# A change to a kernel

A Trainium2 kernel in raw Bass for eight cores. Each change is traced through the code before it is run; then its result is given, and at the end why.

## The inputs

From the reference program:

~~~python
D_MODEL = 1024
BATCH = 8
SEQ = 8192
DEPTH = 1
HEAD_DIM = 64
N_Q_HEADS = 8
N_KV_HEADS = 2
GQA_GROUP = N_Q_HEADS // N_KV_HEADS
D_ATTN = N_Q_HEADS * HEAD_DIM
D_KV = N_KV_HEADS * HEAD_DIM
D_CONV = D_MODEL - D_ATTN
D_MIX = D_ATTN + D_CONV
D_IN = D_ATTN + 2 * D_KV + 3 * D_CONV
WINDOW = 128
BLOCK = 128
CONV_WIDTH = 3
D_FF = 2816
ROPE_THETA = 10000.0
EPS = 1e-6
N_MOD = 6
def setup_inputs(seed: int = 0) -> dict:
    key = jax.random.key(seed)
    ks = jax.random.split(key, 20)
    f32 = jnp.float32
    nrm = lambda k, shape, scale: (jax.random.normal(k, shape, f32) * scale)
    gain = lambda k, shape: 1.0 + 0.05 * jax.random.normal(k, shape, f32)
    L = DEPTH
    return {
        "x": jax.random.normal(ks[0], (BATCH, SEQ, D_MODEL), f32),
        "c": jax.random.normal(ks[1], (BATCH, D_MODEL), f32),
        "positions": jnp.arange(SEQ, dtype=jnp.int32)[None, :]
                     + jax.random.randint(ks[2], (BATCH, 1), 0, 4096, dtype=jnp.int32),
        "ada_w": nrm(ks[3], (L, D_MODEL, N_MOD * D_MODEL), 0.5 * D_MODEL ** -0.5),
        "ada_b": nrm(ks[4], (L, N_MOD * D_MODEL), 0.02),
        "norm1_g": gain(ks[5], (L, D_MODEL)),
        "w_in": nrm(ks[6], (L, D_MODEL, D_IN), D_MODEL ** -0.5),
        "b_in": nrm(ks[7], (L, D_IN), 0.02),
        "conv_w": nrm(ks[8], (L, CONV_WIDTH, D_CONV), CONV_WIDTH ** -0.5),
        "attn_sinks": nrm(ks[9], (L, N_Q_HEADS), 0.5),
        "out_norm_attn_g": gain(ks[10], (L, D_ATTN)),
        "out_norm_conv_g": gain(ks[11], (L, D_CONV)),
        "w_o": nrm(ks[12], (L, D_MIX, D_MODEL), D_MIX ** -0.5),
        "norm2_g": gain(ks[13], (L, D_MODEL)),
        "w_up": nrm(ks[14], (L, D_MODEL, 2 * D_FF), D_MODEL ** -0.5),
        "ffn_conv_w": nrm(ks[15], (L, CONV_WIDTH, D_FF), CONV_WIDTH ** -0.5),
        "ffn_conv_b": nrm(ks[16], (L, D_FF), 0.02),
        "w_down": nrm(ks[17], (L, D_FF, D_MODEL), D_FF ** -0.5),
        "final_norm_g": gain(ks[18], (D_MODEL,)),
    }
~~~

## The kernel

This version passes the check below. Parts that the changes do not touch are left out, as marked.

~~~python
import math
from contextlib import ExitStack
import numpy as np
import concourse.bass as bass
import concourse.mybir as mybir
from concourse.bass_utils import run_bass_kernel_spmd
F32 = mybir.dt.float32
BF16 = mybir.dt.bfloat16
I32 = mybir.dt.int32
AF = mybir.ActivationFunctionType
ALU = mybir.AluOpType
D = 1024
DFF = 2816
NJ = DFF // 128
T = 512
EPS = 1e-6
C1 = 6.28125
C2 = 2 * math.pi - 6.28125
NWI = 2
NWU = 4
NA1 = 3
NWD = 8
DNB = 4
NSG = 4
A_KIND = ["q", "q", "q", "q", "k"] + ["xs", "gb", "gc"] * 4
DELTA = 0.10
MSPAN = 0.84
def staged(n, names, cost):
    for t in range(n + len(names) - 1):
        for s in range(len(names) - 1, -1, -1):
            if 0 <= t - s < n:
                yield names[s], t - s
        yield None, cost
def weight_units():
    yield from (("ada", v, kc) for v in (0, 1) for kc in range(8))
    yield from (("win", p, h) for p in range(9) for h in range(2))
    yield from (("ada", 2, kc) for kc in range(8))
    yield from (("wo", kc, 0) for kc in range(8))
    yield from (("ada", v, kc) for v in (3, 4, 5) for kc in range(8))
    yield from (("wup", j, h) for j in range(4) for h in range(2))
    for t in range(NJ):
        if 0 < t < NJ - 3:
            yield from (("wup", t + 3, h) for h in range(2))
        yield "wdn", t, 0
UNITS = list(weight_units())
def pieces(kind, i):
    for u, (k, p, _) in enumerate(UNITS):
        if k == kind and p == i:
            yield "st", u
# ... lines 50 to 118 left out
        yield None, 1.2
    yield from staged(4, ["tr2", "ev2"], 2.2)
def ffn_order(c):
    for t in range(NJ + 2):
        if t < NJ:
            yield "gate", t
        if t in (1, 2):
            yield "ldx", t - 1
        if 1 <= t < NJ + 1:
            yield "val", t - 1
            yield "conv", t - 1
        if 2 <= t < NJ + 2:
            yield "silu", t - 2
            yield "mul", t - 2
        if c == 0 and 0 < t < NJ - 3:
            yield from pieces("wup", t + 3)
        if c == 0 and t < NJ:
            yield from pieces("wdn", t)
        yield None, 3.6 if 0 < t < NJ else 1.8 if t <= NJ else 0.5
    for ph in range(2):
        for j in range(0, NJ, DNB):
            yield "dn", ph * NJ + j
            yield None, 1.1 * min(DNB, NJ - j)
        for tt in range(4):
            yield "dn_ev", ph * 4 + tt
            if tt % 2 == 1:
                yield None, 1.0
    yield "sq3", 0
    yield None, 1.0
    yield "rstd3", 0
    yield None, 1.0
    for hf in range(2):
        yield "fin", hf
        yield None, 1.0
def schedule(NCH):
    out = [(n, 0, i) for n, i in mixer_order(0) if n is not None]
    ffn = [(n, c, i) for c in range(NCH) for n, i in ffn_order(c)]
    mix = [(n, c, i) for c in range(1, NCH) for n, i in mixer_order(c)]
    TF = sum(i for n, i in ffn_order(0) if n is None)
    TM = sum(i for n, i in mixer_order(1) if n is None)
    tf = tm = 0.0
    fi = mi = 0
    started = 0
    while fi < len(ffn) or mi < len(mix):
        if mi < len(mix) and (fi >= len(ffn) or tm <= tf):
            n, c, i = mix[mi]
            if c != started:
                started = c
                tm = max(tm, c - 1 + DELTA)
                continue
            mi += 1
            if n is None:
                tm += i / TM * MSPAN
            else:
                out.append((n, c, i))
        else:
            n, c, i = ffn[fi]
            fi += 1
            if n is None:
                tf += i / TF
            else:
                out.append((n, c, i))
    return out
def score_tiles(c, qb):
    kbs = (["prev"] if c * 4 + qb > 0 else []) + ["cur"]
    return [(g, kb) for g in range(2) for kb in kbs]
# ... lines 185 to 187 left out
    def use(key, bank):
        uses[key] = (bank, count[bank])
        count[bank] += 1
# ... lines 191 to 211 left out
        elif n in ("atr", "wo"):
# ... lines 213 to 223 left out
def build_nc(S):
    NCH = S // T
# ... lines 226 to 228 left out
    def din(name, shape, dt=F32):
        return nc.dram_tensor(name, shape, dt, kind="ExternalInput").ap()
    x_d = din("x", [S, D])
# ... lines 232 to 254 left out
    out_d = nc.dram_tensor("out", [S, D], F32, kind="ExternalOutput").ap()
    ws_bf = nc.dram_tensor("ws_bf", [9 + NJ, 128, 8 * 256], BF16, kind="Internal").ap()
    wdn_bf = nc.dram_tensor("wdn_bf", [DFF, D], BF16, kind="Internal").ap()
    with ExitStack() as stack:
        def sb(name, shape, dt=F32):
            return stack.enter_context(nc.sbuf_tensor("sb_" + name, shape, dt))
        def sem(name):
            return stack.enter_context(nc.semaphore(name))
        ps = [stack.enter_context(nc.psum_tensor(f"ps{i}", [128, 512], F32)) for i in range(8)]
        psb = [p[:].bitcast(BF16) for p in ps]
        xin = [sb(f"xin{i}", [128, 4, D]) for i in range(2)]
        hTm = sb("hTm", [128, 8, T], BF16)
        hTf = sb("hTf", [128, 8, T], BF16)
        wsi = [sb(f"wsi{i}", [128, 8, 256], BF16) for i in range(NWI)]
        wsu = [sb(f"wsu{i}", [128, 8, 256], BF16) for i in range(NWU)]
        wdn_all = sb("wdn", [128, NWD, 512], BF16)
        wdn = [wdn_all[:, i, :] for i in range(NWD)]
        stg = [sb(f"stg{i}", [128, D]) for i in range(NSG)]
        wd_ob = [sb(f"wd_ob{i}", [128, D], BF16) for i in range(2)]
        Wo_sb = sb("Wo_sb", [128, 8, D], BF16)
        qkraw = sb("qkraw", [128, 5, T], BF16)
        qr = sb("qr", [128, 4, T], BF16)
        kz = [[sb(f"kz{s}{g}", [128, T], BF16) for g in range(2)] for s in range(2)]
        posi = sb("posi", [128, T], I32)
# ... lines 279 to 286 left out
        xn = [pT_all[:, 2 * i:2 * i + 2, :].rearrange("p a t -> p (a t)") for i in range(4)]
# ... lines 288 to 296 left out
        a1b = [sb(f"a1b{i}", [128, T]) for i in range(NA1)]
# ... lines 298 to 301 left out
        stt_ = sb("stt_", [128, 24])
        rs_v = sb("rs_v", [128, 24])
        rs_y = sb("rs_y", [128, 24])
        expo = sb("expo", [128, 8])
        rc_i = sb("rc_i", [128, 4])
        den = sb("den", [128, 8])
        rec = sb("rec", [128, 8])
        junk_m = cbuf[1][:].bitcast(BF16)
        junk_f = a1b[1][:].bitcast(BF16)
        ccol = sb("ccol", [128, 8])
        ca = sb("ca", [128, 8])
        ca_bf = sb("ca_bf", [128, 8], BF16)
        ca_rep = wdn_all[:, 0:2, :].rearrange("p a t -> p (a t)").rearrange("p (k m) -> p k m", k=8)
        adabc = sb("adabc", [128, 32])
        modc = sb("modc", [128, 32])
# ... lines 317 to 327 left out
        gcat = sb("gcat", [128, 8])
# ... lines 329 to 332 left out
        g_b = [hTf[:].rearrange("p k t -> p (k t)").bitcast(F32)[:, 0:D], gfin_b[:]]
# ... lines 334 to 344 left out
        d_small = sem("d_small")
        d_stg = [sem(f"d_stage{i}") for i in range(NSG)]
        d_swi = [sem(f"d_win_out{i}") for i in range(NWI)]
        d_swu = [sem(f"d_wup_out{i}") for i in range(NWU)]
        d_wdo = [sem(f"d_wdown_out{i}") for i in range(2)]
        d_gfin = sem("d_gfin")
        d_x = [[sem(f"d_x{i}{h}") for h in range(2)] for i in range(2)]
        d_xf = [[sem(f"d_xfirst{i}{h}") for h in range(2)] for i in range(2)]
        d_out = [[sem(f"d_out{i}{h}") for h in range(2)] for i in range(2)]
        d_pos = sem("d_pos")
        d_wi = [sem(f"d_wsi{i}") for i in range(NWI)]
        d_wu = [sem(f"d_wsu{i}") for i in range(NWU)]
        d_wd = [sem(f"d_wdn{i}") for i in range(NWD)]
        s_ca = sem("act_ca")
        s_const = sem("dve_const")
        s_ada = sem("pe_ada_shift")
        s_castv = sem("dve_cast")
        s_castp = sem("pool_cast")
        s_mod = sem("dve_mod")
        s_rr = sem("dve_rr")
        s_trig = sem("act_trig")
        s_sq = sem("act_sq")
        s_sqa = sem("act_sq_attn")
        s_sq3 = sem("act_sq_final")
        s_xn = [sem("pool_xn1"), sem("dve_xn2")]
        s_rt = sem("pool_rope")
        s_kz0 = sem("pool_kz0")
        s_uin = sem("pool_conv_in")
        s_uout = sem("pool_conv_out")
        s_c0 = sem("act_conv0")
        s_ysq = sem("act_ysq")
# ... lines 376 to 383 left out
        s_rstd = [sem(f"pool_rstd{w}") for w in range(3)]
# ... lines 385 to 389 left out
        def freed(key):
            b, n = uses[key]
            return ps_free[b], n + 1
        def filled(key):
            b, n = uses[key]
            return ps_full[b], n + 1
        def on_pool(u):
            return UNITS[u][0] in ("ada", "win", "wup")
        def cast(u):
            return (s_castp if on_pool(u) else s_castv), sum(on_pool(x) == on_pool(u) for x in range(u + 1))
        unit_no = {x: u for u, x in enumerate(UNITS)}
        def target(u):
            kind, p, h = UNITS[u]
            if kind == "ada":
                return adasb[p][:, h, :]
            if kind == "wo":
                return Wo_sb[:, p, :]
            if kind == "wdn":
                return wd_ob[p % 2][:]
            buf = wsi[p % NWI] if kind == "win" else wsu[p % NWU]
            return buf[:, 4 * h:4 * h + 4, :].rearrange("p k n -> p (k n)")
        def source(u):
            kind, p, h = UNITS[u]
            if kind == "ada":
                return adaw_d[h * 128:(h + 1) * 128, p * D:(p + 1) * D]
            if kind == "wo":
                return wo_d[p * 128:(p + 1) * 128, :]
            if kind == "wdn":
                return wdn_d[p * 128:(p + 1) * 128, :]
            return (winl_d if kind == "win" else wupl_d)[p, :, h * D:(h + 1) * D]
        def wait_target(e, u):
            kind, p, _ = UNITS[u]
            e.wait_ge(d_stg[u % NSG], 16 * (u // NSG + 1))
            if kind == "ada" and p in (3, 5):
                e.wait_ge(s_ada, 1 if p == 3 else 2)
            elif kind == "ada" and p == 4:
                e.wait_ge(*filled(("g", 0, 1)))
            elif kind == "wo":
                e.wait_ge(*filled(("modc", 0, 0)))
            elif kind == "win" and p >= NWI:
                e.wait_ge(*filled(("win", 0, 2 * (p - NWI) + 1)))
                e.wait_ge(d_swi[p % NWI], 16 * (p // NWI))
            elif kind == "wup" and p >= NWU:
                e.wait_ge(*filled(("val", 0, p - NWU)))
                e.wait_ge(d_swu[p % NWU], 16 * (p // NWU))
            elif kind == "wdn" and p >= 2:
                e.wait_ge(d_wdo[p % 2], 16 * (p // 2))
        def loads(k, first, n):
            return sum(x % n == k % n for x in range(first, k + 1))
        block = stack.enter_context(nc.Block())
        @block.tensor
        def _(e):
            def start_use(key):
                b, n = uses[key]
                if n > 0:
                    e.wait_ge(ps_free[b], n)
                return ps[b], psb[b], ps_full[b]
            e.wait_ge(s_const, 2)
            for n, c, i in order:
# ... lines 449 to 560 left out
                elif n in ("gate", "val"):
# ... lines 562 to 567 left out
                    if n == "gate" and i == 0:
                        for tt in range(4):
                            e.wait_ge(*freed(("tr2", c, tt)))
                    off = 0 if n == "gate" else 128
                    p, _, full = start_use((n, c, i))
# ... lines 573 to 576 left out
                elif n == "dn":
                    ph, j0 = divmod(i, NJ)
                    j1 = min(j0 + DNB, NJ)
                    for tt in range(4):
                        if j0 == 0:
                            start_use(("dn", c, ph * 4 + tt))
                        for j in range(j0, j1):
                            k = (c * 2 + ph) * NJ + j
                            if tt == 0:
                                e.wait_ge(d_wd[k % NWD], 16 * (k // NWD + 1))
                                if ph == 0:
                                    e.wait_ge(*freed(("val", c, j)))
                            ins = e.matmul(ps[tt][:, :], lhsT=fT[:, j, tt * 128:(tt + 1) * 128], rhs=wdn[k % NWD],
                                           start=j == 0, stop=j == NJ - 1)
# ... lines 591 to 595 left out
        def _(e):
            na = 0
            e.wait_ge(d_small, 17 * 16)
            e.activation(out=ca[:], in_=ccol[:], func=AF.Silu).then_inc(s_ca, 1)
            e.activation(out=esink[:], in_=sinks_b[:], func=AF.Exp).then_inc(s_ca, 1)
            for n, c, i in order:
                slot = c % 2
                if n == "trig":
                    e.wait_ge(s_rr, c + 1)
                    if c == 0:
                        e.wait_ge(s_const, 2)
                    e.activation(out=sinT[:], in_=rr[:], func=AF.Sin)
                    na += 1
                    e.activation(out=absr[:], in_=rr[:], func=AF.Abs).then_inc(a_seq, 1)
                    e.wait_ge(a_seq, na)
                    e.activation(out=cosT[:], in_=absr[:], func=AF.Sin, bias=halfpi[:, 0:1], scale=-1.0).then_inc(s_trig, 1)
                elif n == "sq1":
                    e.wait_ge(s_trig, c + 1)
                    for tt in range(4):
                        if tt % 2 == 0:
                            if c < 2:
                                e.wait_ge(d_xf[c][tt // 2], 16)
                            else:
                                e.wait_ge(d_x[slot][tt // 2], 16 * (c // 2))
                        if 8 * c + tt > 0:
                            e.wait_ge(s_sq, 8 * c + tt)
                        e.activation(out=junk_m, in_=xin[slot][:, tt, :], func=AF.Square, scale=1.0 / 32,
                                     accum_out=stt_[:, tt:tt + 1]).then_inc(s_sq, 1)
                elif n == "sq2":
                    for tt in range(4):
# ... lines 626 to 628 left out
                            e.wait_ge(s_sqa, 4 * (c + 1))
                        else:
                            e.wait_ge(s_sq, 8 * c + 4 + tt)
                        e.activation(out=junk_m, in_=xin[slot][:, tt, :], func=AF.Square, scale=1.0 / 32,
                                     accum_out=stt_[:, 4 + tt:5 + tt]).then_inc(s_sq, 1)
                elif n == "sq3":
                    for tt in range(4):
                        e.wait_ge(*freed(("dn", c, tt)))
                        e.wait_ge(*freed(("dn", c, 4 + tt)))
                        if tt == 0:
                            e.wait_ge(*freed(("val", c, NJ - 1)))
                        else:
                            e.wait_ge(s_sq3, 4 * c + tt)
                        e.activation(out=junk_f, in_=xin[slot][:, tt, :], func=AF.Square, scale=1.0 / 32,
                                     accum_out=stt_[:, 8 + tt:9 + tt]).then_inc(s_sq3, 1)
                elif n in ("ev1", "ev2"):
                    hT, ac, sh = (hTm, a1c, sh1) if n == "ev1" else (hTf, a2c, sh2)
                    if c == 0 and i == 0:
                        e.wait_ge(s_mod, 1 if n == "ev1" else 2)
                    key = ("tr1" if n == "ev1" else "tr2", c, i)
                    b, _ = uses[key]
                    e.wait_ge(*filled(key))
                    for kc in (2 * i, 2 * i + 1):
                        ins = e.activation(out=hT[:, kc, :], in_=psb[b][:, (kc % 2) * T:(kc % 2 + 1) * T],
                                           func=AF.Identity, bias=sh[:, kc:kc + 1], scale=ac[:, kc:kc + 1])
                    ins.then_inc(ps_free[b], 1)
                elif n == "win_ev" and i < 17:
# ... lines 656 to 659 left out
                    if kind in ("q", "k"):
                        e.wait_ge(*filled(key))
                        e.activation(out=qkraw[:, i, :], in_=ps[b][:, :], func=AF.Identity,
                                     bias=bcol[:, i:i + 1]).then_inc(ps_free[b], 1)
                    elif kind == "xs":
                        e.wait_ge(*filled(key))
                        if cc >= 2:
                            e.wait_ge(*freed(("win", c, i - 5)))
                        e.activation(out=xs_sb[cc % 2][:], in_=ps[b][:, :], func=AF.Identity,
                                     bias=bcol[:, i:i + 1]).then_inc(ps_free[b], 1)
                    elif kind == "gb":
                        e.wait_ge(*freed(key))
                        e.activation(out=cbuf[cc % 2][:], in_=ub[cc % 2][:, 2:T + 2], func=AF.Copy,
                                     scale=cw[:, cc * 3 + 2:cc * 3 + 3]).then_inc(s_c0, 1)
                    else:
                        e.wait_ge(*freed(key))
                        e.activation(out=ysq[cc][:], in_=yT[:, 4 + cc, :], func=AF.Square).then_inc(s_ysq, 1)
                elif n == "sc":
                    for k in range(len(score_tiles(c, i))):
                        key = ("sc", c, i * 4 + k)
                        b, _ = uses[key]
                        e.wait_ge(*filled(key))
                        e.activation(out=pT[(i * 4 + k) % 8], in_=ps[b][:, :], func=AF.Exp,
                                     scale=0.125).then_inc(ps_free[b], 1)
                elif n == "anorm":
                    e.wait_ge(*freed(("pv", c, 2 * i + 1)))
# ... lines 686 to 688 left out
                    e.activation(out=junk_m[:, 0:512], in_=yat[:], func=AF.Square, scale=512 ** -0.5,
                                 accum_out=stt_[:, 12 + i:13 + i]).then_inc(s_sqa, 1)
                elif n == "aev":
                    key = ("atr", c, i)
                    b, _ = uses[key]
                    e.wait_ge(*filled(key))
                    e.activation(out=yT[:, 0:4, i * 128:(i + 1) * 128],
                                 in_=psb[b][:, 0:512].rearrange("p (k t) -> p k t", k=4),
                                 func=AF.Copy).then_inc(ps_free[b], 1)
                elif n == "conv":
                    k = c * NJ + i
                    b, _ = uses[("gate", c, i)]
                    e.wait_ge(*filled(("gate", c, i)))
                    if k >= NA1:
                        e.wait_ge(*freed(("val", *divmod(k - NA1, NJ))))
                    if c > 0 and i < NA1 and k % NA1 == 1:
                        e.wait_ge(s_sq3, 4 * c)
                    e.activation(out=a1b[k % NA1][:], in_=ps[b][:, :], func=AF.Identity, bias=fcb[:, i:i + 1],
                                 scale=fcw[:, i * 3 + 2:i * 3 + 3])
                    if c > 0 and i == 0:
                        e.wait_ge(s_fixc, 2 * c)
                    e.activation(out=gcar[:, i, :], in_=ps[b][:, T - 2:T], func=AF.Copy).then_inc(s_car, 1)
                elif n == "silu":
                    k = c * NJ + i
                    e.wait_ge(*freed(("gate", c, i)))
                    if c > 0:
                        e.wait_ge(s_fix, k - NJ + 1)
                    e.activation(out=a1b[k % NA1][:], in_=a1b[k % NA1][:], func=AF.Silu).then_inc(s_silu, 1)
        @block.vector
        def _(e):
# ... lines 719 to 732 left out
                for g in range(2):
                    e.memset(kz[s][g][:], 0.0)
            e.wait_ge(s_ca, 2)
            e.tensor_copy(out=ca_bf[:], in_=ca[:]).then_inc(s_const, 1)
            e.tensor_copy(out=ca_rep, in_=ca[:, :].unsqueeze(2).broadcast_to([128, 8, 128])).then_inc(s_const, 1)
            for n, c, i in order:
                slot = sK = c % 2
                if n == "st" and not on_pool(i):
                    kind, p, _ = UNITS[i]
                    wait_target(e, i)
                    if kind == "wo":
                        if p == 0:
                            e.wait_ge(*freed(("g", 0, 1)))
                        e.scalar_tensor_tensor(out=target(i), in0=stg[i % NSG][:], scalar=gcat[:, p:p + 1], in1=g_b[0],
                                               op0=ALU.mult, op1=ALU.mult).then_inc(s_castv, 1)
                    elif kind == "wdn":
                        if p == 0:
                            e.wait_ge(*freed(("g", 1, 1)))
                        e.tensor_tensor(out=target(i), in0=stg[i % NSG][:], in1=g_b[1], op=ALU.mult).then_inc(s_castv, 1)
                elif n == "gev":
                    e.wait_ge(*filled(("g", i, 0)))
                    e.wait_ge(*filled(("g", i, 1)))
                    for h in range(2):
                        b, _ = uses[("g", i, h)]
                        e.tensor_tensor(out=g_b[i][:, h * 512:(h + 1) * 512], in0=ps[b][:, :],
                                        in1=g_b[i][:, h * 512:(h + 1) * 512], op=ALU.add).then_inc(ps_free[b], 1)
                elif n == "mod":
                    k = 16 * i
                    ac, ng = ((a1c, n1g), (a2c, n2g))[i]
                    e.wait_ge(*filled(("modc", 0, i)))
                    e.tensor_tensor(out=modc[:, k:k + 16], in0=ps[0][:, 0:16], in1=adabc[:, k:k + 16],
                                    op=ALU.add).then_inc(ps_free[0], 1)
                    e.wait_ge(*freed(("modc", 0, i)))
                    e.scalar_tensor_tensor(out=ac[:], in0=modc[:, k + 8:k + 16], scalar=1.0, in1=ng[:],
                                           op0=ALU.add, op1=ALU.mult).then_inc(s_mod, 1)
                elif n == "rope_a":
                    e.wait_ge(d_pos, 16 * (c + 1))
# ... lines 770 to 773 left out
                    e.wait_ge(v_seq, nv + 1)
                    e.tensor_scalar(out=ang[:], in0=kf[:], scalar1=invf[:, 0:1], scalar2=None, op0=ALU.mult).then_inc(v_seq, 1)
                    e.wait_ge(v_seq, nv + 2)
                    e.tensor_scalar(out=cosT[:], in0=ang[:], scalar1=1.0 / (2 * math.pi), scalar2=None,
                                    op0=ALU.mult).then_inc(v_seq, 1)
                    e.wait_ge(v_seq, nv + 3)
                    e.tensor_copy(out=posi[:], in_=cosT[:]).then_inc(v_seq, 1)
# ... lines 781 to 783 left out
                elif n == "rope_b":
                    e.wait_ge(v_seq, nv)
                    e.scalar_tensor_tensor(out=rr[:], in0=kf[:], scalar=-C1, in1=ang[:], op0=ALU.mult, op1=ALU.add).then_inc(v_seq, 1)
                    e.wait_ge(v_seq, nv + 1)
                    e.scalar_tensor_tensor(out=rr[:], in0=kf[:], scalar=-C2, in1=rr[:], op0=ALU.mult, op1=ALU.add).then_inc(v_seq, 1)
                    e.wait_ge(v_seq, nv + 2)
                    nv += 2
                    e.tensor_scalar(out=rr[:], in0=rr[:], scalar1=3.1415925, scalar2=-3.1415925, op0=ALU.min,
                                    op1=ALU.max).then_inc(s_rr, 1)
                elif n == "xn2":
                    if i == 0:
                        e.wait_ge(s_rstd[1], c + 1)
                    e.tensor_scalar(out=xn[i], in0=xin[slot][:, i, :], scalar1=rs_y[:, 4 + i:5 + i],
                                    scalar2=None, op0=ALU.mult).then_inc(s_xn[1], 1)
                elif n == "win_ev" and i >= 17:
                    key = ("win", c, i)
                    b, _ = uses[key]
                    e.wait_ge(*filled(key))
                    e.tensor_tensor(out=Vaug[sK][:, i - 17, :, 0:64], in0=ps[b][:, 0:128].rearrange("p (g d) -> p g d", g=2),
                                    in1=bv_b[:].rearrange("p (g d) -> p g d", g=2), op=ALU.add).then_inc(ps_free[b], 1)
                elif n == "win_ev" and A_KIND[i] == "gb":
# ... lines 805 to 808 left out
                    bc = bcol[:, i:i + 1]
                    e.wait_ge(*filled(key))
                    e.wait_ge(*freed(("win", c, i - 1)))
                    if 4 * c + cc >= 2:
# ... lines 813 to 815 left out
                    e.scalar_tensor_tensor(out=ub[s2][:, 2:T + 2], in0=ps[b][:, :], scalar=bc, in1=xs_sb[s2][:],
                                           op0=ALU.add, op1=ALU.mult).then_inc(ps_free[b], 1)
                    e.wait_ge(s_uin, 4 * c + cc + 1)
                    e.wait_ge(s_c0, 4 * c + cc + 1)
                    e.scalar_tensor_tensor(out=cbuf[s2][:], in0=ub[s2][:, 1:T + 1], scalar=cw[:, cc * 3 + 1:cc * 3 + 2],
                                           in1=cbuf[s2][:], op0=ALU.mult, op1=ALU.add).then_inc(v_seq, 1)
                    e.wait_ge(v_seq, nv + 1)
                    e.scalar_tensor_tensor(out=cbuf[s2][:], in0=ub[s2][:, 0:T], scalar=cw[:, cc * 3:cc * 3 + 1],
                                           in1=cbuf[s2][:], op0=ALU.mult, op1=ALU.add).then_inc(v_seq, 1)
                    nv += 2
                elif n == "win_ev" and A_KIND[i] == "gc":
# ... lines 827 to 829 left out
                    e.wait_ge(v_seq, nv)
                    e.wait_ge(*filled(key))
                    e.scalar_tensor_tensor(out=yT[:, 4 + cc, :], in0=ps[b][:, :], scalar=bcol[:, i:i + 1],
                                           in1=cbuf[cc % 2][:], op0=ALU.add, op1=ALU.mult).then_inc(ps_free[b], 1)
                elif n == "rope_ev":
                    key = ("rope_mm", c, i)
# ... lines 836 to 887 left out
                elif n == "conv":
# ... lines 889 to 896 left out
                    e.scalar_tensor_tensor(out=a1[:, 2:T], in0=ps[b][:, 0:T - 2], scalar=fcw[:, i * 3:i * 3 + 1],
                                           in1=a1[:, 2:T], op0=ALU.mult, op1=ALU.add).then_inc(ps_free[b], 1)
                elif n == "mul":
                    k = c * NJ + i
                    b, _ = uses[("val", c, i)]
                    e.wait_ge(s_silu, k + 1)
                    e.wait_ge(*filled(("val", c, i)))
                    e.tensor_tensor(out=fT[:, i, :], in0=a1b[k % NA1][:], in1=ps[b][:, :], op=ALU.mult).then_inc(ps_free[b], 1)
                elif n == "dn_ev":
                    ph, tt = divmod(i, 4)
                    e.wait_ge(*filled(("dn", c, i)))
                    xc = xin[slot][:, tt, ph * 512:(ph + 1) * 512]
                    e.tensor_tensor(out=xc, in0=xc, in1=ps[tt][:, :], op=ALU.add).then_inc(ps_free[tt], 1)
                elif n == "fin":
                    e.wait_ge(s_rstd[2], c + 1)
                    if c == 0 and i == 0:
                        e.wait_ge(d_gfin, 16)
                    for tt in (i * 2, i * 2 + 1):
                        e.scalar_tensor_tensor(out=xin[slot][:, tt, :], in0=xin[slot][:, tt, :], scalar=rs_y[:, 8 + tt:9 + tt],
                                               in1=gfin_b[:], op0=ALU.mult, op1=ALU.mult).then_inc(s_fin, 1)
        @block.gpsimd
        def _(e):
            np_ = 0
            def add_eps(cols, src, np_):
                e.tensor_scalar(out=rs_v[:, cols], in0=src, scalar1=EPS, scalar2=None, op0=ALU.add).then_inc(p_seq, 1)
                e.wait_ge(p_seq, np_ + 1)
                return np_ + 1
            def load_pos(c):
                e.dma_start(out=posi[:], in_=pos_d[0:1, c * T:(c + 1) * T].partition_broadcast(128)).then_inc(d_pos, 16)
            load_pos(0)
            e.wait_ge(s_const, 2)
            for n, c, i in order:
                if n == "st":
                    kind, p, h = UNITS[i]
                    if on_pool(i):
                        wait_target(e, i)
                        e.tensor_copy(out=target(i), in_=stg[i % NSG][:]).then_inc(s_castp, 1)
                    if kind == "wdn":
                        e.wait_ge(*cast(i))
                        e.dma_start(out=wdn_bf[p * 128:(p + 1) * 128, :], in_=wd_ob[p % 2][:]).then_inc(d_wdo[p % 2], 16)
                    elif h == 1 and kind in ("win", "wup"):
                        e.wait_ge(*cast(i))
                        if kind == "win":
# ... lines 940 to 953 left out
                elif n == "silu" and i == NJ - 1 and c + 1 < NCH:
# ... lines 955 to 958 left out
                    e.tensor_tensor(out=gfix[:, :, 1:2], in0=gcar[:, :, 1:2], in1=w0, op=ALU.mult)
                    e.tensor_tensor(out=gfix[:, :, 0:1], in0=gcar[:, :, 0:1], in1=w0, op=ALU.mult)
                    e.tensor_tensor(out=gtmp[:], in0=gcar[:, :, 1:2], in1=w1, op=ALU.mult).then_inc(s_fixc, 1)
                    e.wait_ge(s_fixc, 2 * c + 1)
                    e.tensor_tensor(out=gfix[:, :, 0:1], in0=gfix[:, :, 0:1], in1=gtmp[:], op=ALU.add).then_inc(s_fixc, 1)
                    e.wait_ge(s_fixc, 2 * c + 2)
                elif n == "xn1":
                    if i == 0:
                        e.wait_ge(s_rstd[0], c + 1)
                        if c > 0:
                            e.wait_ge(*filled(("tr2", c - 1, 3)))
                    e.tensor_scalar(out=xn[i], in0=xin[c % 2][:, i, :], scalar1=rs_y[:, i:i + 1],
                                    scalar2=None, op0=ALU.mult).then_inc(s_xn[0], 1)
                elif n == "win_ev" and i < 17 and A_KIND[i] == "gb":
                    cc = (i - 5) // 3
                    s2 = cc % 2
                    if cc >= 2:
                        e.wait_ge(*freed(("win", c, i - 5)))
                    elif c > 0:
# ... lines 978 to 986 left out
                elif n == "rope_ev":
# ... lines 988 to 992 left out
                    if i >= 2:
                        e.wait_ge(s_qk, 5 * c + i - 1)
                    e.tensor_tensor(out=ta[:], in0=qkraw[:, i, :], in1=cosT[:], op=ALU.mult).then_inc(s_rt, 1)
                    e.wait_ge(s_rt, 5 * c + i + 1)
                    e.wait_ge(*freed(("rope_mm", c, i)))
# ... lines 998 to 1006 left out
                elif n in ("rstd1", "rstd2", "rstd3"):
                    w = int(n[-1]) - 1
                    if w < 2:
                        e.wait_ge(s_sq, 8 * c + 4 * w + 4)
                        if c > 0:
                            e.wait_ge(s_xn[w], 4 * c)
                    else:
                        e.wait_ge(s_sq3, 4 * (c + 1))
                        if c > 0:
                            e.wait_ge(s_fin, 4 * c)
                    np_ = add_eps(slice(4 * w, 4 * w + 4), stt_[:, 4 * w:4 * w + 4], np_)
                    e.tensor_tensor(out=rs_y[:, 4 * w:4 * w + 4], in0=rs_v[:, 4 * w:4 * w + 4], in1=expo[:, 0:4],
                                    op=ALU.pow).then_inc(s_rstd[w], 1)
                elif n == "rcs":
                    e.wait_ge(*freed(("css", c, 0)))
# ... lines 1022 to 1028 left out
                    e.tensor_tensor(out=rs_y[:, 12 + i:13 + i], in0=rs_v[:, 12 + i:13 + i], in1=expo[:, 0:1],
                                    op=ALU.pow).then_inc(s_rsa, 1)
                elif n == "fin":
                    t0 = c * T + i * 256
                    e.wait_ge(s_fin, 4 * c + 2 * (i + 1))
                    e.dma_start(out=out_d[t0:t0 + 256, :].rearrange("(t p) d -> p t d", p=128),
                                in_=xin[c % 2][:, i * 2:(i + 1) * 2, :]).then_inc(d_out[c % 2][i], 16)
            for s in range(2):
                for h in range(2):
                    if NCH > s:
                        e.wait_ge(d_out[s][h], 16 * ((NCH - s + 1) // 2))
        @block.sync
        def _(e):
            def small(dst, src):
                e.dma_start(out=dst, in_=src).then_inc(d_small, 16)
            small(ccol[:], ccol_d[:, :])
            small(adabc[:], adabc_d[:, :])
# ... lines 1046 to 1059 left out
            small(g_b[1], adabg_d[1:2, :].partition_broadcast(128))
            def load_x(c, half):
                t0 = c * T + half * 256
                e.dma_start(out=xin[c][:, half * 2:half * 2 + 2, :],
                            in_=x_d[t0:t0 + 256, :].rearrange("(t p) d -> p t d", p=128)).then_inc(d_xf[c][half], 16)
            def load_stage(u):
                e.dma_start(out=stg[u % NSG][:], in_=source(u)).then_inc(d_stg[u % NSG], 16)
            for half in range(2):
                load_x(0, half)
            for u in range(NSG):
                load_stage(u)
            def load_wi(k):
                c, p = divmod(k, 9)
                if c == 1:
                    e.wait_ge(d_swi[p % NWI], 16 * (p // NWI + 1))
                c0, p0 = divmod(k - NWI, 9)
                if c0 == 0:
                    e.wait_ge(d_swi[p0 % NWI], 16 * (p0 // NWI + 1))
                e.wait_ge(*filled(("win", c0, 20 if p0 == 8 else 2 * p0 + 1)))
                e.dma_start(out=wsi[k % NWI][:], in_=ws_bf[p].rearrange("p (k n) -> p k n", k=8)).then_inc(d_wi[k % NWI], 16)
            def load_wu(k):
                c, j = divmod(k, NJ)
                if c == 1:
                    e.wait_ge(d_swu[j % NWU], 16 * (j // NWU + 1))
                c0, j0 = divmod(k - NWU, NJ)
                if c0 == 0:
                    e.wait_ge(d_swu[j0 % NWU], 16 * (j0 // NWU + 1))
                e.wait_ge(*filled(("val", c0, j0)))
                e.dma_start(out=wsu[k % NWU][:], in_=ws_bf[9 + j].rearrange("p (k n) -> p k n", k=8)).then_inc(d_wu[k % NWU], 16)
            def load_wd(k):
# ... lines 1090 to 1095 left out
                if k >= NWD:
# ... lines 1097 to 1099 left out
                    else:
                        e.wait_ge(*filled(("dn", cp0 // 2, cp0 % 2 * 4 + 3)))
                e.dma_start(out=wdn[k % NWD], in_=wdn_bf[j * 128:(j + 1) * 128, ph * 512:(ph + 1) * 512]
                            ).then_inc(d_wd[k % NWD], 16)
            issued = {"wi": 9, "wu": NJ, "wd": 0}
            for n, c, i in order:
# ... lines 1106 to 1112 left out
                elif n == "ada" and i == 5 and NCH > 1:
                    e.wait_ge(*filled(("g", 1, 1)))
                    for half in range(2):
                        load_x(1, half)
                elif n == "win" and i % 2 == 0 and i < 17:
                    upto = min(c * 9 + i // 2 + NWI, 9 * NCH)
                    for k in range(issued["wi"], upto):
                        load_wi(k)
                    issued["wi"] = max(issued["wi"], upto)
                elif n == "ldx" and 0 < c < NCH - 1:
                    e.wait_ge(d_out[(c + 1) % 2][i], 16 * ((c + 1) // 2))
                    t0 = (c + 1) * T + i * 256
                    e.dma_start(out=xin[(c + 1) % 2][:, i * 2:i * 2 + 2, :],
                                in_=x_d[t0:t0 + 256, :].rearrange("(t p) d -> p t d", p=128)).then_inc(d_x[(c + 1) % 2][i], 16)
                elif n == "val":
                    upto = min(c * NJ + i + NWU + 1, NJ * NCH)
                    for k in range(issued["wu"], upto):
                        load_wu(k)
                    issued["wu"] = max(issued["wu"], upto)
                    if c == 0 and i == NJ - 1:
# ... lines 1133 to 1141 left out
def _host_consts():
# ... lines 1143 to 1155 left out
    invf = np.tile(inv, 4)[:, None].astype(np.float32)
    return ident, rperm, masks, invf
def _col(v):
    v = np.asarray(v, dtype=np.float32)
    return np.ascontiguousarray(v.reshape(-1, 128).T)
# ... lines 1161 to 1185 left out
    val = w_up[:, DFF:].reshape(8, 128, NJ, 128)
# ... lines 1187 to 1219 left out
def run(x, c, positions, shared, n_cores, S):
    nc = build_nc(S)
    in_maps = []
    for b in range(n_cores):
        m = dict(shared)
        m["x"] = np.ascontiguousarray(np.asarray(x[b], np.float32))
        m["pos"] = np.ascontiguousarray(np.asarray(positions[b], np.int32)[None, :])
        m["ccol"] = _col(np.asarray(c[b], np.float32))
        in_maps.append(m)
    res = run_bass_kernel_spmd(nc, in_maps, core_ids=list(range(n_cores)))
    return np.stack([np.asarray(r["out"], np.float32) for r in res.results], axis=0), res
def kernel(x, c, positions, ada_w, ada_b, norm1_g, w_in, b_in, conv_w, attn_sinks, out_norm_attn_g, out_norm_conv_g,
           w_o, norm2_g, w_up, ffn_conv_w, ffn_conv_b, w_down, final_norm_g):
    x = np.asarray(x)
    B, S, _ = x.shape
    shared = _prep_shared(ada_w, ada_b, norm1_g, w_in, b_in, conv_w, attn_sinks, out_norm_attn_g, out_norm_conv_g, w_o,
                          norm2_g, w_up, ffn_conv_w, ffn_conv_b, w_down, final_norm_g)
    out, _ = run(x, np.asarray(c), np.asarray(positions), shared, B, S)
    return out.astype(np.float32)
~~~

## The check

Each version is built for the chip and then run in the instruction-level simulator with its race detector on. The run must end, and the outputs must be finite and agree with the reference within bounds. A version can fail by a data race, a semaphore race, a deadlock, NaN or inf, wrong values, a read of memory that it has not written, or a refusal by the build. The simulator fills memory that was never written with NaN and refuses most reads of bytes that still belong to an earlier tile.

## Change 1, to the kernel above

~~~diff
--- before.py
+++ after.py
@@ -122,11 +122,18 @@
     for t in range(NJ + 2):
         if t < NJ:
             yield "gate", t
-        if t in (1, 2):
-            yield "ldx", t - 1
+        if c > 0 and t in (8, 10):
+            yield "ldx", t // 2 - 4
         if 1 <= t < NJ + 1:
             yield "val", t - 1
             yield "conv", t - 1
+        if c > 0 and t in (1, 2):
+            yield "sq3", 2 * t - 2
+            yield "sq3", 2 * t - 1
+        if c > 0 and t == 2:
+            yield "rstd3", 0
+        if c > 0 and t in (3, 4):
+            yield "fin", t - 3
         if 2 <= t < NJ + 2:
             yield "silu", t - 2
             yield "mul", t - 2
@@ -138,21 +145,18 @@
     for ph in range(2):
         for j in range(0, NJ, DNB):
             yield "dn", ph * NJ + j
+            if c == 0 and ph == 1 and j < 2 * DNB:
+                yield "ldx", j // DNB
             yield None, 1.1 * min(DNB, NJ - j)
         for tt in range(4):
             yield "dn_ev", ph * 4 + tt
             if tt % 2 == 1:
                 yield None, 1.0
-    yield "sq3", 0
-    yield None, 1.0
-    yield "rstd3", 0
-    yield None, 1.0
-    for hf in range(2):
-        yield "fin", hf
-        yield None, 1.0
+LAST = [("sq3", 0), ("sq3", 1), ("sq3", 2), ("sq3", 3), ("rstd3", 0), ("fin", 0), ("fin", 1)]
 def schedule(NCH):
     out = [(n, 0, i) for n, i in mixer_order(0) if n is not None]
-    ffn = [(n, c, i) for c in range(NCH) for n, i in ffn_order(c)]
+    ffn = [(n, c - (n in ("sq3", "rstd3", "fin")), i) for c in range(NCH) for n, i in ffn_order(c)]
+    ffn += [(n, NCH - 1, i) for n, i in LAST]
     mix = [(n, c, i) for c in range(1, NCH) for n, i in mixer_order(c)]
     TF = sum(i for n, i in ffn_order(0) if n is None)
     TM = sum(i for n, i in mixer_order(1) if n is None)
@@ -262,14 +266,14 @@
             return stack.enter_context(nc.semaphore(name))
         ps = [stack.enter_context(nc.psum_tensor(f"ps{i}", [128, 512], F32)) for i in range(8)]
         psb = [p[:].bitcast(BF16) for p in ps]
-        xin = [sb(f"xin{i}", [128, 4, D]) for i in range(2)]
+        xin = [sb(f"xin{i}", [128, 4, D]) for i in range(3)]
         hTm = sb("hTm", [128, 8, T], BF16)
         hTf = sb("hTf", [128, 8, T], BF16)
         wsi = [sb(f"wsi{i}", [128, 8, 256], BF16) for i in range(NWI)]
         wsu = [sb(f"wsu{i}", [128, 8, 256], BF16) for i in range(NWU)]
         wdn_all = sb("wdn", [128, NWD, 512], BF16)
         wdn = [wdn_all[:, i, :] for i in range(NWD)]
-        stg = [sb(f"stg{i}", [128, D]) for i in range(NSG)]
+        stg = [xin[2][:, i, :] for i in range(NSG)]
         wd_ob = [sb(f"wd_ob{i}", [128, D], BF16) for i in range(2)]
         Wo_sb = sb("Wo_sb", [128, 8, D], BF16)
         qkraw = sb("qkraw", [128, 5, T], BF16)
@@ -307,7 +311,7 @@
         den = sb("den", [128, 8])
         rec = sb("rec", [128, 8])
         junk_m = cbuf[1][:].bitcast(BF16)
-        junk_f = a1b[1][:].bitcast(BF16)
+        junk_f = xn[0]
         ccol = sb("ccol", [128, 8])
         ca = sb("ca", [128, 8])
         ca_bf = sb("ca_bf", [128, 8], BF16)
@@ -348,9 +352,9 @@
         d_swu = [sem(f"d_wup_out{i}") for i in range(NWU)]
         d_wdo = [sem(f"d_wdown_out{i}") for i in range(2)]
         d_gfin = sem("d_gfin")
-        d_x = [[sem(f"d_x{i}{h}") for h in range(2)] for i in range(2)]
+        d_x = [[sem(f"d_x{i}{h}") for h in range(2)] for i in range(3)]
         d_xf = [[sem(f"d_xfirst{i}{h}") for h in range(2)] for i in range(2)]
-        d_out = [[sem(f"d_out{i}{h}") for h in range(2)] for i in range(2)]
+        d_out = [[sem(f"d_out{i}{h}") for h in range(2)] for i in range(3)]
         d_pos = sem("d_pos")
         d_wi = [sem(f"d_wsi{i}") for i in range(NWI)]
         d_wu = [sem(f"d_wsu{i}") for i in range(NWU)]
@@ -366,7 +370,7 @@
         s_sq = sem("act_sq")
         s_sqa = sem("act_sq_attn")
         s_sq3 = sem("act_sq_final")
-        s_xn = [sem("pool_xn1"), sem("dve_xn2")]
+        s_xn = [sem("dve_xn1"), sem("dve_xn2")]
         s_rt = sem("pool_rope")
         s_kz0 = sem("pool_kz0")
         s_uin = sem("pool_conv_in")
@@ -599,7 +603,7 @@
             e.activation(out=ca[:], in_=ccol[:], func=AF.Silu).then_inc(s_ca, 1)
             e.activation(out=esink[:], in_=sinks_b[:], func=AF.Exp).then_inc(s_ca, 1)
             for n, c, i in order:
-                slot = c % 2
+                slot = c % 3
                 if n == "trig":
                     e.wait_ge(s_rr, c + 1)
                     if c == 0:
@@ -616,7 +620,7 @@
                             if c < 2:
                                 e.wait_ge(d_xf[c][tt // 2], 16)
                             else:
-                                e.wait_ge(d_x[slot][tt // 2], 16 * (c // 2))
+                                e.wait_ge(d_x[slot][tt // 2], 16 * ((c + 1) // 3))
                         if 8 * c + tt > 0:
                             e.wait_ge(s_sq, 8 * c + tt)
                         e.activation(out=junk_m, in_=xin[slot][:, tt, :], func=AF.Square, scale=1.0 / 32,
@@ -632,15 +636,14 @@
                         e.activation(out=junk_m, in_=xin[slot][:, tt, :], func=AF.Square, scale=1.0 / 32,
                                      accum_out=stt_[:, 4 + tt:5 + tt]).then_inc(s_sq, 1)
                 elif n == "sq3":
-                    for tt in range(4):
-                        e.wait_ge(*freed(("dn", c, tt)))
-                        e.wait_ge(*freed(("dn", c, 4 + tt)))
-                        if tt == 0:
-                            e.wait_ge(*freed(("val", c, NJ - 1)))
-                        else:
-                            e.wait_ge(s_sq3, 4 * c + tt)
-                        e.activation(out=junk_f, in_=xin[slot][:, tt, :], func=AF.Square, scale=1.0 / 32,
-                                     accum_out=stt_[:, 8 + tt:9 + tt]).then_inc(s_sq3, 1)
+                    e.wait_ge(*freed(("dn", c, i)))
+                    e.wait_ge(*freed(("dn", c, 4 + i)))
+                    if i == 0:
+                        e.wait_ge(*filled(("tr2", min(c + 1, NCH - 1), 3)))
+                    if 4 * c + i > 0:
+                        e.wait_ge(s_sq3, 4 * c + i)
+                    e.activation(out=junk_f, in_=xin[slot][:, i, :], func=AF.Square, scale=1.0 / 32,
+                                 accum_out=stt_[:, 8 + i:9 + i]).then_inc(s_sq3, 1)
                 elif n in ("ev1", "ev2"):
                     hT, ac, sh = (hTm, a1c, sh1) if n == "ev1" else (hTf, a2c, sh2)
                     if c == 0 and i == 0:
@@ -701,8 +704,6 @@
                     e.wait_ge(*filled(("gate", c, i)))
                     if k >= NA1:
                         e.wait_ge(*freed(("val", *divmod(k - NA1, NJ))))
-                    if c > 0 and i < NA1 and k % NA1 == 1:
-                        e.wait_ge(s_sq3, 4 * c)
                     e.activation(out=a1b[k % NA1][:], in_=ps[b][:, :], func=AF.Identity, bias=fcb[:, i:i + 1],
                                  scale=fcw[:, i * 3 + 2:i * 3 + 3])
                     if c > 0 and i == 0:
@@ -736,19 +737,19 @@
             e.tensor_copy(out=ca_bf[:], in_=ca[:]).then_inc(s_const, 1)
             e.tensor_copy(out=ca_rep, in_=ca[:, :].unsqueeze(2).broadcast_to([128, 8, 128])).then_inc(s_const, 1)
             for n, c, i in order:
-                slot = sK = c % 2
+                slot, sK = c % 3, c % 2
                 if n == "st" and not on_pool(i):
                     kind, p, _ = UNITS[i]
                     wait_target(e, i)
                     if kind == "wo":
                         if p == 0:
                             e.wait_ge(*freed(("g", 0, 1)))
-                        e.scalar_tensor_tensor(out=target(i), in0=stg[i % NSG][:], scalar=gcat[:, p:p + 1], in1=g_b[0],
+                        e.scalar_tensor_tensor(out=target(i), in0=stg[i % NSG], scalar=gcat[:, p:p + 1], in1=g_b[0],
                                                op0=ALU.mult, op1=ALU.mult).then_inc(s_castv, 1)
                     elif kind == "wdn":
                         if p == 0:
                             e.wait_ge(*freed(("g", 1, 1)))
-                        e.tensor_tensor(out=target(i), in0=stg[i % NSG][:], in1=g_b[1], op=ALU.mult).then_inc(s_castv, 1)
+                        e.tensor_tensor(out=target(i), in0=stg[i % NSG], in1=g_b[1], op=ALU.mult).then_inc(s_castv, 1)
                 elif n == "gev":
                     e.wait_ge(*filled(("g", i, 0)))
                     e.wait_ge(*filled(("g", i, 1)))
@@ -790,11 +791,16 @@
                     nv += 2
                     e.tensor_scalar(out=rr[:], in0=rr[:], scalar1=3.1415925, scalar2=-3.1415925, op0=ALU.min,
                                     op1=ALU.max).then_inc(s_rr, 1)
-                elif n == "xn2":
+                elif n in ("xn1", "xn2"):
+                    w = int(n == "xn2")
                     if i == 0:
-                        e.wait_ge(s_rstd[1], c + 1)
-                    e.tensor_scalar(out=xn[i], in0=xin[slot][:, i, :], scalar1=rs_y[:, 4 + i:5 + i],
-                                    scalar2=None, op0=ALU.mult).then_inc(s_xn[1], 1)
+                        e.wait_ge(s_rstd[w], c + 1)
+                        if w == 0 and c > 0:
+                            e.wait_ge(*filled(("tr2", c - 1, 3)))
+                        if w == 0 and c > 1:
+                            e.wait_ge(s_sq3, 4 * (c - 1))
+                    e.tensor_scalar(out=xn[i], in0=xin[slot][:, i, :], scalar1=rs_y[:, 4 * w + i:4 * w + i + 1],
+                                    scalar2=None, op0=ALU.mult).then_inc(s_xn[w], 1)
                 elif n == "win_ev" and i >= 17:
                     key = ("win", c, i)
                     b, _ = uses[key]
@@ -930,7 +936,7 @@
                     kind, p, h = UNITS[i]
                     if on_pool(i):
                         wait_target(e, i)
-                        e.tensor_copy(out=target(i), in_=stg[i % NSG][:]).then_inc(s_castp, 1)
+                        e.tensor_copy(out=target(i), in_=stg[i % NSG]).then_inc(s_castp, 1)
                     if kind == "wdn":
                         e.wait_ge(*cast(i))
                         e.dma_start(out=wdn_bf[p * 128:(p + 1) * 128, :], in_=wd_ob[p % 2][:]).then_inc(d_wdo[p % 2], 16)
@@ -962,13 +968,6 @@
                     e.wait_ge(s_fixc, 2 * c + 1)
                     e.tensor_tensor(out=gfix[:, :, 0:1], in0=gfix[:, :, 0:1], in1=gtmp[:], op=ALU.add).then_inc(s_fixc, 1)
                     e.wait_ge(s_fixc, 2 * c + 2)
-                elif n == "xn1":
-                    if i == 0:
-                        e.wait_ge(s_rstd[0], c + 1)
-                        if c > 0:
-                            e.wait_ge(*filled(("tr2", c - 1, 3)))
-                    e.tensor_scalar(out=xn[i], in0=xin[c % 2][:, i, :], scalar1=rs_y[:, i:i + 1],
-                                    scalar2=None, op0=ALU.mult).then_inc(s_xn[0], 1)
                 elif n == "win_ev" and i < 17 and A_KIND[i] == "gb":
                     cc = (i - 5) // 3
                     s2 = cc % 2
@@ -1032,11 +1031,11 @@
                     t0 = c * T + i * 256
                     e.wait_ge(s_fin, 4 * c + 2 * (i + 1))
                     e.dma_start(out=out_d[t0:t0 + 256, :].rearrange("(t p) d -> p t d", p=128),
-                                in_=xin[c % 2][:, i * 2:(i + 1) * 2, :]).then_inc(d_out[c % 2][i], 16)
-            for s in range(2):
+                                in_=xin[c % 3][:, i * 2:(i + 1) * 2, :]).then_inc(d_out[c % 3][i], 16)
+            for s in range(3):
                 for h in range(2):
                     if NCH > s:
-                        e.wait_ge(d_out[s][h], 16 * ((NCH - s + 1) // 2))
+                        e.wait_ge(d_out[s][h], 16 * ((NCH - s + 2) // 3))
         @block.sync
         def _(e):
             def small(dst, src):
@@ -1063,7 +1062,7 @@
                 e.dma_start(out=xin[c][:, half * 2:half * 2 + 2, :],
                             in_=x_d[t0:t0 + 256, :].rearrange("(t p) d -> p t d", p=128)).then_inc(d_xf[c][half], 16)
             def load_stage(u):
-                e.dma_start(out=stg[u % NSG][:], in_=source(u)).then_inc(d_stg[u % NSG], 16)
+                e.dma_start(out=stg[u % NSG], in_=source(u)).then_inc(d_stg[u % NSG], 16)
             for half in range(2):
                 load_x(0, half)
             for u in range(NSG):
@@ -1119,11 +1118,12 @@
                     for k in range(issued["wi"], upto):
                         load_wi(k)
                     issued["wi"] = max(issued["wi"], upto)
-                elif n == "ldx" and 0 < c < NCH - 1:
-                    e.wait_ge(d_out[(c + 1) % 2][i], 16 * ((c + 1) // 2))
-                    t0 = (c + 1) * T + i * 256
-                    e.dma_start(out=xin[(c + 1) % 2][:, i * 2:i * 2 + 2, :],
-                                in_=x_d[t0:t0 + 256, :].rearrange("(t p) d -> p t d", p=128)).then_inc(d_x[(c + 1) % 2][i], 16)
+                elif n == "ldx" and c + 2 < NCH:
+                    if c > 0:
+                        e.wait_ge(d_out[(c - 1) % 3][i], 16 * ((c - 1) // 3 + 1))
+                    t0 = (c + 2) * T + i * 256
+                    e.dma_start(out=xin[(c + 2) % 3][:, i * 2:i * 2 + 2, :],
+                                in_=x_d[t0:t0 + 256, :].rearrange("(t p) d -> p t d", p=128)).then_inc(d_x[(c + 2) % 3][i], 16)
                 elif n == "val":
                     upto = min(c * NJ + i + NWU + 1, NJ * NCH)
                     for k in range(issued["wu"], upto):
~~~

### Trace

1. Hunks in order.
 - `ffn_order`: `ldx` moves to t = 8, 10 for c > 0, and behind `dn` 22 and 26 for c = 0; `sq3`, `rstd3`, `fin` move into the next chunk's FFN, with `sq3` split by tile.
 - `schedule`: shifts c by one for these names and appends `LAST`.
 - `xin` has three slots; `stg[i]` becomes `xin[2][:, i, :]`; `junk_f` becomes `xn[0]`.
 - `d_x` and `d_out` gain a slot; `s_xn[0]` is renamed.
 - ACT: `slot = c % 3`, new `d_x` count, per-tile `sq3`, one wait dropped in `conv`.
 - DVE: `slot, sK = c % 3, c % 2`; `stg` uses without `[:]`; `xn1` taken over.
 - Pool: `stg` use, `xn1` removed, `fin` and the final drain on three slots.
 - Sync: `load_stage` operand; `ldx` loads chunk c+2.

2. Emission order. TF = 1.8 (t=0) + 21·3.6 + 1.8 (t=22) + 0.5 (t=23) + 2·(24.2+2) = 132.1. Chunk c−1's `sq3` 0,1 come at tf = c + 0.014; `sq3` 2,3 and `rstd3` at c + 0.041; `fin` 0 at c + 0.068; `fin` 1 at c + 0.095. Mixer c+1 starts at `c - 1 + DELTA` in its own numbering, that is at c + 0.10, and spans 0.84. Mixer c therefore ends near c − 0.06. All the shifted work of chunk c−1 lies after mixer c and before mixer c+1. For the last chunk, `LAST` follows everything. c = 0 emits no shifted names, so chunk −1 never occurs.

3. Space and shapes. `xin` grows by 4·1024·4 = 16384 bytes a partition; four `stg` buffers of 4096 go away, so the sum is unchanged. `stg[i]` is an AP [128, 1024] fp32. `xn[0]` is two 512-wide bf16 planes, 1024 elements, matching the `sq3` tile, and is built before `junk_f` names it. Four semaphores are added.

4. Does an `xin` slot get reloaded too early? At `ldx` c = 1 the load is chunk 3 into slot 0 after `d_out[0][i]` ≥ 16, chunk 0's store. At c = 4: chunk 6, slot 0, 16·(3//3+1) = 32, chunk 3's store. At c = 13, the last for 16 chunks: chunk 15, slot 0, 16·(12//3+1) = 80, chunk 12 being the fifth store. The store waits `s_fin`, and DVE's `fin` waits `s_rstd[2]`, which follows the `sq3` reads. The store is emitted at t = 3, 4 and the reload at t = 8, 10, so the wait looks back. Full multiples of 16 are waited for, which the Trainium skill's DMA page requires before data counts as landed.

5. Do the consumers count alike? ACT `sq1` waits `16 * ((c + 1) // 3)`: chunk 2 → 16 on slot 2, chunk 3 → 16 on slot 0, chunk 4 → 16 on slot 1, chunk 5 → 32 on slot 2, chunk 15 → 80 on slot 0 (loads 3, 6, 9, 12, 15). Chunks 0 and 1 use `d_xf`. The drain gives 18//3 = 6, 17//3 = 5, 16//3 = 5 for 16 chunks, the number of stores per slot. Closed.

6. `xin[2]` as staging. Chunk 2 is loaded at `ldx` c = 0 with no wait of its own: `if c > 0:` skips it. Can a cast still be reading? Units count 16+18+8+8+24+8+36+22 = 140; the last four, 136 to 139, are `wdn` 18 to 21, in `stg` 0 to 3, all cast by DVE. Their `st` items come by t = 21, long before `dn` 22. Who holds Sync back? By `dn` 22, PE has needed `wdn_bf` rows of `j` = 0 to 21, so Sync has issued those loads, each reading DRAM that a `d_wdo` store wrote after `e.wait_ge(*cast(i))`. The waits in `load_wd` are partly left out. Independently, the `gfin_b` load signalled by `d_gfin` overwrites `g_b[1]`, which every `wdn` cast reads, and that load too must come behind the last cast; its place is not printed. Either route orders Sync behind `cast(139)`, and DVE's cumulative `s_castv` covers units 136 to 138. Earlier readers of each slot precede the staging load that replaced their data. No printed line opens this.

7. `junk_f` on `xn[0]`. Earlier readers are the `tr2` transposes of chunk c+1; `sq3` i = 0 waits `filled(("tr2", min(c + 1, NCH - 1), 3))`, the last of four, and the Trainium skill's TensorE page says matmuls complete in program order. That item precedes `sq3` by step 2, so no cycle. Next writer: `xn1` of chunk m, which waits `s_sq3` ≥ 4(m−1) for m > 1, meaning chunks 0 to m−2. For m = 2 that is 4, chunk 0, issued in FFN 1 before mixer 2. `pT` writes of `sc` follow through `tr1` and `ev1`. Between tiles, `s_sq3` ≥ 4c+i orders the junk writes; the first has none to follow. Closed.

8. Removed waits. `conv` waited `s_sq3` because the junk was `a1b[1]`; now nothing but the FFN chain uses `a1b[1]`, and `freed(("val", ...))` remains. The old `val` wait in `sq3` went for the same reason.

9. `stt_[:, 8:12]` and `rs_y[:, 8:12]`. Can `sq3` of chunk c overwrite before `rstd3` of c−1 has read? `sq3` waits `freed(("dn", c, i))`; DVE's `dn_ev` of c is behind `fin` of c−1, which waited `s_rstd[2]` ≥ c. `rstd3` waits `s_fin` ≥ 4c before rewriting `rs_y`. Ordered.

10. `xn1` on DVE. It reads `xin` and `rs_y[:, 0:4]` after `s_rstd[0]` ≥ c+1, which follows `s_sq`, hence the x DMA. Output is SBUF bf16 and the operands start at partition 0. `rstd1` still waits `s_xn[0]` ≥ 4c, now a real cross-engine wait. Pool loses its wait on `tr2` of c−1. Does a later Pool write need it? `rope_ev` waits `freed(("rope_mm", c, i))`; conv input waits on `win` banks; neither writes `xn`. PE's `rope_mm` lies behind the previous chunk's scores, so `kz` reuse stays ordered. Closed for the printed lines.

11. Blocking. ACT `sq3` waits on older `dn_ev`; Pool `rstd3` on `sq3`; DVE `fin` on `rstd3`; Sync `ldx` on `fin`. At `ldx`, t = 8, weight panels up to j = 11 have been issued by `val` 6, so `fin` at t = 4 cannot need a later Sync item. Every wait points backwards in `order`.

12. `sK` keeps `Vaug` on two slots. A left-out DVE line that indexed a two-slot array by `slot` would go out of range; that cannot be read off the page.

13. Weighing: no printed line gives a fault. The riskiest new access is the unguarded load of chunk 2 over the staging bytes; it is held by the `d_wdo` chain from `e.wait_ge(*cast(i))` through the `wdn_bf` loads, partly unprinted. The `xn[0]` junk is held by the `tr2` wait and `s_sq3`. The forecast is a pass, with doubt left for those lines.

Verdict before the run: it passes the check (chance of passing: 82 in 100).

### Result

The version passed the check. It also gave the right result on a Trainium2 chip.

## Why change 1 passed

A near version deadlocked:

~~~text
DeadlockException: Deadlock detected!
simulate(): machine quiescent with 5 timeline(s) still parked — deadlock:
  Core 0: ACT waits for an instruction of its own.
  Core 0: ACT is stuck at I-20325 (EventSemaphore, just before kernel.py:709): act_sq_final (Sem171) is 0 and must be >= 4. ACT I-20332 (Activation, kernel.py:645) would add 1, but comes 7 instructions after this wait, on the same engine; 63 more instructions would add to it.
[cut]
~~~

From that version to this one:

~~~diff
--- before.py
+++ after.py
@@ -705,6 +705,4 @@
                     if k >= NA1:
                         e.wait_ge(*freed(("val", *divmod(k - NA1, NJ))))
-                    if c > 0 and i < NA1 and k % NA1 == 1:
-                        e.wait_ge(s_sq3, 4 * c)
                     e.activation(out=a1b[k % NA1][:], in_=ps[b][:, :], func=AF.Identity, bias=fcb[:, i:i + 1],
                                  scale=fcw[:, i * 3 + 2:i * 3 + 3])
~~~

The place where this could most easily have broken is ACT's own order around `sq3`. In the kernel before the change `sq3` of chunk c−1 closed that chunk's FFN, so `conv` could wait `s_sq3` ≥ 4c and look back. Now `if c > 0 and t in (1, 2):` emits it after `yield "conv", t - 1`, inside chunk c's FFN.

At c = 1, k = 22 + i, and 22 % 3 = 1 picks i = 0. `conv` 0 would wait for 4 with all four `sq3` of chunk 0 still behind it on ACT. The near version kept that wait. Its message says so: `act_sq_final` is 0, must be ≥ 4, and the next increment "comes 7 instructions after this wait, on the same engine"; 1 + 63 = 64 = 4·16 increments. The diff between the versions removes just those two lines.

Removal is safe because of `junk_f = xn[0]`. The wait existed because `junk_f` was `a1b[1]`, which `conv` writes. The new buffer has its own guards: `filled(("tr2", min(c + 1, NCH - 1), 3))` before the first junk write and `e.wait_ge(s_sq3, 4 * (c - 1))` before `xn1`.

The rule, from the code and the message: an engine waiting in order for an increment that stands later in its own stream never gets it.

The trace in hindsight. The forecast was right. Steps 7 and 8 decided it: the junk moved off `a1b`, so the removed `conv` wait guarded nothing. The trace did not notice that keeping that wait would have deadlocked.

Step 11 is false in "weight panels up to j = 11 have been issued by `val` 6": `upto` is c·22 + 6 + 5 and `range` excludes it, so the last panel is j = 10. Its conclusion stands, since `fin` at t = 4 needs fewer.

Step 6 rested on left-out lines, the `load_wd` waits and the place of the `gfin_b` load; step 12 likewise left its array index open. The passing run and the chip result leave no failure shown there, but do not print those lines.

To carry over. When work is moved later in an engine's program order, check every wait on its semaphore on that same engine: one that now precedes the increments hangs. Drop such a wait only if the buffer it guarded is no longer shared, or if its accesses are ordered another way.
